# A change to a kernel

A Trainium2 kernel in raw Bass. Each change is traced through the code before it is run; then its result is given, and at the end why.

## The inputs

From the reference program:

~~~python
D_MODEL = 1024
BATCH = 1
SEQ = 256
DEPTH = 2
N_MIXERS = 2
N_A = (DEPTH + 1) // 2
N_B = DEPTH // 2
SSM_EXPAND = 2
D_INNER = SSM_EXPAND * D_MODEL
SSM_HEAD_DIM = 64
SSM_HEADS = D_INNER // SSM_HEAD_DIM
SSM_GROUPS = 8
SSM_HPG = SSM_HEADS // SSM_GROUPS
SSM_STATE = 128
CONV_K = 4
CONV_DIM = D_INNER + 2 * SSM_GROUPS * SSM_STATE
SSM_IN_DIM = D_INNER + CONV_DIM + SSM_HEADS
NORM_GROUP = D_INNER // SSM_GROUPS
CHUNK = 128
DT_MIN = 0.001
DT_MAX = 0.1
MLA_HEADS = 16
Q_LORA = 384
KV_LORA = 256
QK_NOPE = 64
QK_ROPE = 32
V_DIM = 64
QK_DIM = QK_NOPE + QK_ROPE
MLA_IN_DIM = Q_LORA + KV_LORA + QK_ROPE
ROPE_THETA = 10000.0
Q_BLOCK = 128
D_FF = 2816
EPS = 1e-6
N_A_LAYERS = DEPTH // 2
N_B_LAYERS = DEPTH - N_A_LAYERS
CONV_WIDTH = 3
N_HEADS = 8
HEAD_DIM = 64
ATT_WIDTH = N_HEADS * HEAD_DIM
RMS_EPS = 1e-6
_drawn_inputs = setup_inputs
def setup_inputs(seed=0):
    out = dict(first_inputs(seed))
    for name, value in second_inputs(seed + 1).items():
        if name != "x":
            out[name + "_2"] = value
    return out
def setup_inputs(seed=0):
    import zlib
    import numpy as np
    out = dict(_drawn_inputs(seed))
    spreads = {}
    factors = {'mla_q_a_norm': 7.234,
     'mla_kv_a_norm': 4.603,
     'mla_q_norm': 7.662,
     'mla_k_norm': 7.533,
     'norm_a_2': 3.686,
     'norm_kv_2': 8.0,
     'norm_b_2': 8.0,
     'norm_f_2': 2.858}
    for name, (base, spread) in spreads.items():
        noise = np.random.default_rng([zlib.crc32(name.encode()), seed]).standard_normal(out[name].shape)
        drawn = base * np.exp(spread * noise) if base else spread * noise
        out[name] = __import__('jax').numpy.asarray(drawn.astype(out[name].dtype))
    for name, factor in factors.items():
        out[name] = (out[name] * factor).astype(out[name].dtype)
    return out
~~~

## The kernel

This version passes the check below. Parts that the changes do not touch are left out, as marked.

~~~python
from contextlib import ExitStack
import numpy as np
import concourse.bass as bass
from concourse import mybir
P = 128
T = 256
TB = T // P
D = 1024
KD = D // P
FF = 2816
KF = FF // P
CW = 256
NC = FF // CW
UNIT = 2048
FIRST = UNIT // 2
RING = 4
DI = 2048
G, R, HP = 8, 4, 64
NH = G * R
# ... lines 20 to 22 left out
QK = NOPE + ROPE
# ... lines 24 to 27 left out
AW = 512
# ... lines 29 to 37 left out
PHASES = ["ffn0", "mamba", "ffn1", "ffn2", "mla", "ffn3", "conv", "stick"]
SSM_NORM, CQ_NORM, NORM_A, NORM_KV, NORM_B = (2 * P + n for n in (32, 48, 53, 61, 69))
def norm_col(i, j):
# ... lines 41 to 52 stand in the diff
    if name[:3] == "ffn":
        return (ffn_norm(int(name[3])),)
    return {"mla": (norm_col(1, 1),)}[name]
def weight_norm(u):
    def first(name):
# ... lines 58 to 65 left out
def unscaled(name):
    return name[:3] == "ffn" or name == "mla"
MAMBA_TURNS = {"dt": 1, "acs": 1, "btok": 1, "xs": 1, "cb": 1, "y": 1, "decay": 0, "state": 0, "g": TB}
SMALLS = 16 * 9
INV_FREQ = (np.float32(1.0) / np.float32(THETA) ** (np.arange(0, ROPE, 2, dtype=np.float32) / np.float32(ROPE)))
WHOLE = 1.5 * 2.0 ** 23
# ... lines 72 to 83 stand in the diff
    return 16 + 4 * s if s < 4 else 4 * (s - 4)
ROUNDS = 12
# ... lines 86 to 113 left out
    for name, first in (("y", 13), ("decay", 12), ("state", 13)):
# ... lines 115 to 118 left out
    last = range(n_u - deep, n_u)
    return [(n, 0) for n in last] + [(n, 1) for n in last]
class Place:
    def __init__(self):
        self.unit = self.split = self.turn = self.high = 0
        self.pair = 0
        self.gate = self.norm = self.sums = self.scaled = 0
        self.square = self.whole = self.pieces = 0
        self.name = self.next = None
    def layers(self):
        for self.name, self.next in zip(PHASES, PHASES[1:] + ["end"]):
            yield self.name
def program(nc, t, out):
# ... lines 132 to 137 stand in the diff
            return ctx.enter_context(nc.semaphore(name))
        def sb(name, shape, dt=F32):
            return ctx.enter_context(nc.sbuf_tensor(name, shape, dt))
        def overlaid(*specs):
            with ExitStack() as inner:
                return [inner.enter_context(nc.sbuf_tensor(*s)) for s in specs]
        decay_rows = nc.dram_tensor("decay_rows", (NH, T), F32).ap()
        raw = sb("raw", [P, RING, UNIT])
        w_hi = sb("w_hi", [P, RING, UNIT], F32R)
        w_lo = sb("w_lo", [P, RING, UNIT], F32R)
        x = sb("x", [P, TB, D])
        xT_hi, xT_lo = overlaid(("xT_hi", [P, KD, T], F32R), ("xT_lo", [P, KD, T], F32R))
        _, t1, _, t2 = overlaid(("_x1", [P, 5 * T], F32), ("t1", [P, 512], F32), ("_x2", [P, 6 * T], F32),
# ... lines 151 to 179 left out
        hT_hi, hT_lo = overlaid(("hT_hi", [P, KF, T], F32R), ("hT_lo", [P, KF, T], F32R))
        BT, CT, Btok, conv, E, xdt, xdtd, state, dtT = overlaid(
# ... lines 182 to 188 left out
        zr1, _, zn0, zr0, _, zn1 = overlaid(
# ... lines 190 to 196 left out
        (sz, _, ys, xsT, off, dtv, dta, dte, dt, ea, dA, nacs, eacs, dend, gss, gms, grs, sz0) = overlaid(
            ("sz", [P, TB, 512], F32), ("_junk", [P, D], F32), ("ys", [P, TB, DI], F32),
            ("xsT", [P, 4, T], F32), ("off", [P, GW], F32), ("dtv", [P, TB, NH], F32), ("dta", [P, TB, NH], F32),
            ("dte", [P, TB, NH], F32), ("dt", [P, TB, NH], F32), ("ea", [P, NH], F32),
            ("dA", [P, TB, NH], F32), ("nacs", [P, TB, NH], F32),
            ("eacs", [P, NH], F32), ("dend", [P, NH], F32), ("gss", [P, TB, G], F32),
# ... lines 203 to 210 left out
        (_, pm, _, pT) = overlaid(
            ("_kv", [P, TB, MH, NOPE + VD + 1], F32), ("pm", [P, 3, 512], F32),
            ("_q1", [P, MH, QK], F32), ("pT", [P, 2, 512], F32))
        (c_sb, g_sb, v_sb, y_sb, _, ct, ft) = overlaid(
            ("c_sb", [P, T], F32), ("g_sb", [P, T], F32), ("v_sb", [P, T], F32), ("y_sb", [P, T], F32),
            ("_xn2", [P, D + TB * D], F32), ("ct", [P, TB, 512], F32), ("ft", [P, 4, T], F32))
        (s_kT, _, s_v, s_qT, s_g, og) = overlaid(
# ... lines 218 to 224 stand in the diff
        sb("region_g", [P, 9024])
        def psum(name, n):
            return ctx.enter_context(nc.psum_tensor(name, [P, n, 512], F32))
        acc = psum("acc", 4)
        tr = psum("tr", 2)
        aux = psum("aux", 2)
# ... lines 231 to 233 left out
        raw_landed = [sem(f"raw_landed{i}") for i in range(RING)]
        hi_ready = sem("hi_ready")
# ... lines 236 to 241 stand in the diff
        tr_read = [sem(f"tr_read{i}") for i in range(2)]
        x_landed = [[sem(f"x_landed{b}{half}") for half in range(2)] for b in range(TB)]
        norms_landed = sem("norms_landed")
        rows_landed = sem("rows_landed")
        cols_ready = sem("cols_ready")
# ... lines 247 to 257 left out
        dve_chain = sem("dve_chain")
# ... lines 259 to 317 left out
        block = ctx.enter_context(nc.Block())
        def bank(p, b):
            return acc[:, 2 * (p % 2) + b, :]
# ... lines 321 to 324 left out
        def acc_free(inst, p, b, n=1):
            inst.then_inc(acc_read[2 * (p % 2) + b], n)
        def turn_done(eng, k, more=0):
            eng.wait_ge(tr_read[k % 2], k // 2 + 1 + more)
        def turn_free(inst, k):
            inst.then_inc(tr_read[k % 2], 1)
# ... lines 331 to 346 left out
        def heads(ap, n):
            return ap.rearrange("p (r l) -> p r l", r=n)
# ... lines 349 to 369 left out
        row_tiles = [(0, 48), (1, 128), (2, NORM_B + 8 - 2 * P), (3, 24)]
        @block.sync
        def _(sp):
# ... lines 373 to 376 left out
            def load(u, pieces, lap=None):
                if lap is not None:
                    sp.wait_ge(lo_ready, lap + (u - RING + 1))
                elif u >= RING:
                    sp.wait_ge(lo_ready, u - RING + 1)
                for dst, src in pieces:
                    sp.dma_start(dst, src).then_inc(raw_landed[u % RING], 16)
# ... lines 384 to 388 left out
            def down_unit(f, u, k0):
                dst = raw[:, u % RING, :].rearrange("p (k n) -> p k n", k=2)
                src = matrix(t["ffn_w_down"][f // 2, f % 2])[:, bass.ds(k0, 2), :]
                return [(dst[:, :, 0:512], src[:, :, 0:512]), (dst[:, :, 512:], src[:, :, 512:])]
            def load_gain():
                if c.next in ("mamba", "conv"):
                    row = t["norm_w"][0, 1] if c.next == "mamba" else t["norm_a_2"][0]
                    sp.dma_start(in_gain[:], across(row, D)).then_inc(gain_landed, 16)
            def ffn(f):
# ... lines 398 to 413 left out
                with sp.Fori(0 if u else 1, NC // 2) as i:
                    for j in range(4):
                        load(u + j, up_unit(f, u + j, j % 2, i * (2 * CW) + j // 2 * CW), 4 * i)
                u += 4 * (NC // 2)
                for j in range(2):
# ... lines 419 to 430 stand in the diff
                    src = matrix(w)[:, k:k + per, c0:c0 + width]
                    a = per // 2
                    load(c.unit, [(dst[:, 0:a], src[:, 0:a]), (dst[:, a:], src[:, a:])])
# ... lines 434 to 476 left out
        def _(pe):
            c = Place()
            def product(o, lh, ll, rh, rl, start, stop, skip=False):
                pe.matmul(o, lh, rh, start=start, stop=False, skip_group_check=skip)
                pe.matmul(o, lh, rl, start=False, stop=False, skip_group_check=skip)
                return pe.matmul(o, ll, rh, start=False, stop=stop, skip_group_check=skip)
            def claim(p, b, more=0):
                acc_done(pe, p - 2, b, more)
            def claim_turn(k, more=0):
                if k >= 2:
                    turn_done(pe, k - 2, more)
# ... lines 488 to 535 left out
            def token_unit(u, p, k0, nk, kt, width, lap=0, tbs=(0, 1), source=(xT_hi, xT_lo), at=0, done=True, mark=None,
# ... lines 537 to 542 left out
                for kk in range(nk):
                    for tb in tbs:
                        ts = slice(tb * P, (tb + 1) * P)
# ... lines 546 to 549 left out
                if done:
                    last.then_inc(unit_used, 1)
                elif mark:
                    last.then_inc(mark, 1)
            def feature_unit(u, p, k0, source=(xT_hi, xT_lo), s0=0):
                pe.wait_ge(lo_ready, u + 1)
# ... lines 556 to 563 left out
                last.then_inc(unit_used, 1)
            def feature_tile(u, p, k0, ft, done=False):
                pe.wait_ge(lo_ready, u + 1)
                for kk in range(4):
                    k = k0 + kk
                    w = slice(kk * 512 + ft * P, kk * 512 + ft * P + P)
                    last = product(bank(p, ft // 2)[:, ft % 2 * T:(ft % 2 + 1) * T], w_hi[:, u % RING, w], w_lo[:, u % RING, w],
# ... lines 571 to 582 stand in the diff
                        ready(n)
                    by_columns = c.next in SCALED and (n, tb) == (n_u - 1, 1)
                    steps = [(kk, nh) for kk in range(2) for nh in range(2)]
                    for kk, nh in sorted(steps, key=lambda s: s[1]) if by_columns else steps:
                        k = 2 * n + kk
                        if k == 0:
                            claim(p + tb, nh)
                        w = slice(kk * D + nh * 512, kk * D + nh * 512 + 512)
                        last = product(bank(p + tb, nh), source[0][:, k, ts], source[1][:, k, ts],
                                       w_hi[:, u % RING, w], w_lo[:, u % RING, w],
                                       k == 0, k == k_tiles - 1)
                        if by_columns and (kk, nh) == (1, 0):
                            last.then_inc(columns_done, 1)
                    if tb:
                        last.then_inc(unit_used, 1)
                    elif n == n_u - 1:
# ... lines 599 to 604 stand in the diff
                    part(n, 1)
                for n, tb in tail_parts(n_u, deep):
                    if (n, tb) == (n_u - 1, 1) and c.next != "end":
                        input_turns(c.next, 0)
# ... lines 609 to 620 left out
            def ffn(f):
# ... lines 622 to 648 left out
                def h_turn(k, lap=0):
                    for tb in range(TB):
                        acc_done(pe, p0 + (k - k0), tb, lap)
                    turn([(ft * T + tb * P, h[:, tb, ft * P:(ft + 1) * P])
                          for ft in range(2) for tb in range(TB)], k, lap)
                with pe.Fori(0, NC // 2) as i:
                    for j in range(2):
# ... lines 656 to 659 left out
                        h_turn(k0 + j, i)
                        token_unit(u + 1, p, 4, 4, KD, 512, lap=4 * i)
                c.unit, c.pair, c.turn = u0 + 2 * NC, p0 + NC, k0 + NC
                if f == 0:
# ... lines 664 to 671 stand in the diff
                def gate_part(quarter, tb):
                    half, second = quarter // 2, quarter % 2
                    token_unit(c.unit + half, c.pair, 2 * quarter, 2, KD, 512, tbs=(tb,), at=FIRST * second,
                               done=tb == 1 and second == 1)
                def dt_part(tb):
                    claim(c.pair + 1, tb)
                    if tb == 0:
                        pe.wait_ge(lo_ready, c.unit + 3)
                    slot, ts = (c.unit + 2) % RING, slice(tb * P, (tb + 1) * P)
# ... lines 681 to 684 left out
                    if tb:
                        last.then_inc(unit_used, 1)
# ... lines 687 to 695 left out
                def small(n, only=None):
                    for name, g in mamba_slots(n):
# ... lines 698 to 708 left out
                        elif name == "acs":
# ... lines 710 to 716 left out
                            end = tr[:, k % 2, (TB + 1) * P:(TB + 1) * P + NH]
# ... lines 718 to 734 left out
                        elif name == "cb":
# ... lines 736 to 740 left out
                            if g < G:
                                if g == 0:
                                    pe.wait_ge(conv_done, 4)
                                for tb in range(TB):
                                    ts = slice(tb * P, (tb + 1) * P)
# ... lines 746 to 798 left out
                def block(u, s, tb, k0, nk, first, last, width, source, at=0, stride=None):
                    pe.wait_ge(lo_ready, u + 1)
                    p, b = mla_bank(s)
                    if first:
                        claim(p0 + p, b)
                    stride = stride or width
                    ts = slice(tb * P, (tb + 1) * P)
                    for kk in range(nk):
                        w = slice(kk * stride + at, kk * stride + at + width)
                        inst = product(bank(p0 + p, b)[:, 0:width], source[0][:, k0 + kk, ts], source[1][:, k0 + kk, ts],
                                       w_hi[:, u % RING, w], w_lo[:, u % RING, w],
                                       first and kk == 0, last and kk == nk - 1)
                    return inst
# ... lines 812 to 1123 left out
        def _(act):
            c = Place()
            linked = [0]
            def link(inst):
                linked[0] += 1
                inst.then_inc(act_chain, 1)
# ... lines 1130 to 1136 stand in the diff
                else:
                    act.wait_ge(raw_landed[u % RING], lap * (32 // RING) + landed[u])
                    act.wait_ge(unit_used, lap + (u - RING + 1))
                norm = weight_norm(u)
# ... lines 1141 to 1146 left out
            def split_to(u):
                while c.split < min(u, n_units):
                    split(c.split)
                    c.split += 1
            def high(dst, at, k, scale, last):
                inst = act.activation(dst, tr[:, k % 2, at:at + P], ACT.Copy, scale=scale)
                if last:
                    inst.then_inc(turn_hi, 1)
            def split_first(u, part):
                if part:
                    act.wait_ge(raw_landed[u], 32)
# ... lines 1158 to 1160 left out
                for half in range(n):
                    at = slice(part * FIRST + half * FIRST // n, part * FIRST + (half + 1) * FIRST // n)
                    act.activation(w_hi[:, u, at], raw[:, u, at], ACT.Copy).then_inc(hi_ready if part else first_hi, 1)
# ... lines 1164 to 1212 left out
            def layer_input():
                for tb in range(TB):
# ... lines 1215 to 1221 left out
                    if tb and c.name in SCALED:
                        split_to(c.unit + 3)
# ... lines 1224 to 1232 stand in the diff
                layer_input() if u0 else opening()
                k0 = c.turn
                split_to(u0 + 4)
                act.wait_ge(rstd_ready, c.norm)
                def gate(n, lap=0):
                    act.wait_ge(unit_used, lap * 4 + (u0 + 2 * n + 2))
                    for tb in range(TB):
                        act.activation(sg[:, tb, :], bank(p0 + n, tb)[:, 0:CW], ACT.Silu,
                                       scale=rstd[:, tb:tb + 1]).then_inc(gated, 1)
                def hidden_high(n, at, lap=0):
                    k = k0 + n
# ... lines 1244 to 1264 stand in the diff
                act.wait_ge(unit_used, c.unit + 2)
                for tb in range(TB):
                    acc_free(act.activation(sz0[:, tb, :], bank(c.pair, tb), ACT.Silu), c.pair, tb)
                for tb in range(TB):
                    if tb:
                        act.wait_ge(unit_used, c.unit + 3)
# ... lines 1271 to 1289 left out
                def small(n):
                    slots = []
# ... lines 1292 to 1294 left out
                    for name, g, k in sorted(slots, key=lambda slot: slot[0] != "decay"):
                        if name == "acs":
# ... lines 1297 to 1299 left out
                            sums = tr[:, k % 2, 0:TB * NH].rearrange("p (b n) -> p b n", b=TB)
# ... lines 1301 to 1397 left out
                split_to(u + 5)
# ... lines 1399 to 1405 stand in the diff
                k0 = c.turn
                split_to(u0 + 4)
                act.wait_ge(rstd_ready, c.norm)
                def read_proj(tb, part):
                    p, b = mla_bank(2 * tb + part)
                    at, width = ((0, 512), (512, 160))[part]
                    if tb:
                        act.wait_ge(unit_used, u0 + 2 + part)
                    else:
                        act.wait_ge(mla_part, 1 + part)
                    acc_free(act.activation(proj[:, tb, at:at + width], bank(p0 + p, b)[:, 0:width], ACT.Copy,
                                            scale=rstd[:, tb:tb + 1]), p0 + p, b)
# ... lines 1418 to 1425 left out
                def latent_high(tb):
                    for j in range(5):
                        k = k0 + MLA_TURNS["p", tb, j // 4]
                        if j % 4 == 0:
                            act.wait_ge(turned, k + 1)
# ... lines 1431 to 1467 left out
                def read_turn(kind, tb, quad):
# ... lines 1469 to 1473 left out
                    else:
                        inst = act.activation(kT[0:QK, 4 * quad:4 * quad + 4, tb * P:(tb + 1) * P], src, ACT.Copy,
                                              scale=kcol[0:QK, :])
                    turn_free(inst, k)
                def exps(r):
                    tb, h0, nh = mla_round(r)
# ... lines 1480 to 1578 left out
            def short_conv():
                layer_input()
                for tb in range(TB):
                    if tb:
                        act.wait_ge(unit_used, c.unit + 2)
# ... lines 1584 to 1587 left out
                for f in range(KD + 1):
                    if f == 1:
                        k = c.turn
                        act.wait_ge(turned, k + 1)
# ... lines 1592 to 1596 left out
                    elif f:
                        p = c.pair + f - 1
                        act.wait_ge(unit_used, c.unit + 2 * f)
                        act.wait_ge(y_ready, f - 1)
                        act.activation(c_sb[:], bank(p, 0)[:, T:2 * T], ACT.Copy)
                        act.activation(g_sb[:], bank(p, 1)[:, T:2 * T], ACT.Silu).then_inc(gate_ready, 1)
                    split_to(c.unit + 2 * f + 4)
                    if f:
                        act.wait_ge(y_ready, f)
# ... lines 1606 to 1612 stand in the diff
                    split_to(c.unit + 4)
                    c.unit += 2
                    act.wait_ge(unit_used, c.unit)
# ... lines 1616 to 1643 left out
                act.wait_ge(unit_used, c.unit)
# ... lines 1645 to 1661 left out
                def out_high(j):
                    act.wait_ge(og_ready, j + 1)
                    act.activation(xT_hi[:, j, :], og[:, j % 2, :], ACT.Copy).then_inc(oT_hi_ready, 1)
                for hd in range(SH):
                    weights(hd)
# ... lines 1667 to 1673 stand in the diff
                act.wait_ge(rope_dve, 1)
                act.activation(sin[:], sin[:], ACT.Sin)
# ... lines 1676 to 1678 left out
                act.activation(strict_b[:], strict[:], ACT.Copy).then_inc(masks_ready, 1)
# ... lines 1680 to 1684 left out
            act.wait_ge(cols_ready, 1)
# ... lines 1686 to 1689 left out
        def _(dve):
            c = Place()
            linked = [0]
            def note(inst):
                linked[0] += 1
                inst.then_inc(dve_chain, 1)
                return linked[0]
            def link(inst):
# ... lines 1698 to 1706 stand in the diff
                    for a, b, n in norm:
# ... lines 1708 to 1713 stand in the diff
                    c.split += 1
            def split_half(u, half):
                at = slice(half * UNIT // 2, (half + 1) * UNIT // 2)
# ... lines 1717 to 1719 left out
                if half:
                    inst.then_inc(lo_ready, 1)
                    c.split = u + 1
            def low(dst, hi, at, k, scale, last):
# ... lines 1724 to 1727 left out
            def input_low(name, tb, halves=(0, 1)):
                for half in halves:
                    c.high += 1
                    dve.wait_ge(turn_hi, c.high)
# ... lines 1732 to 1763 left out
            def result(tb):
                dve.wait_ge(rstd_ready, 2 * c.norm + tb + 1)
# ... lines 1766 to 1773 left out
            def last_sums(scale):
                for n, (tb, nh) in enumerate(((0, 0), (0, 1), (1, 0), (1, 1))):
                    if tb:
                        dve.wait_ge(last_half, nh + 1)
                    else:
                        dve.wait_ge(half_done, c.sums)
                    xs = x[:, tb, 512 * nh:512 * (nh + 1)]
                    acc_free(dve.scalar_tensor_tensor(xs, bank(c.pair + tb, nh), scale, xs, ALU.mult, ALU.add),
# ... lines 1782 to 1794 stand in the diff
                             c.pair + tb, nh)
                if c.next == "end":
                    last_sums(scale)
                else:
                    dve.wait_ge(half_done, c.sums)
                    add(0, 0)
                    add(0, 1)
                    if c.next in SCALED:
                        scale_input(c.next, 0)
                        split_to(c.unit + 2)
                        input_low(c.next, 0, (0,))
                        c.pieces += 1
                        dve.wait_ge(columns_done, c.pieces)
                        add(1, 0)
                        dve.wait_ge(unit_used, c.unit)
                        add(1, 1)
                        input_low(c.next, 0, (1,))
                    else:
                        input_low(c.next, 0)
                        dve.wait_ge(unit_used, c.unit)
                        add(1, 0)
                        add(1, 1)
                c.pair += 2
            def ffn(f):
                u0, p0 = c.unit, c.pair
                layer_input() if u0 else opening()
                k0, h0, g0 = c.turn, c.high, c.gate
                split_to(u0 + 4)
                dve.wait_ge(rstd_ready, 2 * c.norm)
                def hidden(n, lap=0):
                    for tb in range(TB):
                        dve.wait_ge(gated, lap * 4 + (g0 + 2 * n + tb + 1))
# ... lines 1827 to 1829 left out
                def hidden_low(n, at, lap=0):
                    k = k0 + n
                    dve.wait_ge(turn_hi, lap * 2 + (h0 + n + 1))
# ... lines 1833 to 1856 stand in the diff
                c.pair += 2
                p0, u0 = c.pair, c.unit
                split_to(u0 + 3)
                def time_steps(k):
                    dve.wait_ge(turned, k + 1)
# ... lines 1862 to 1873 left out
                def small(n, conv_step=None):
                    for name, g in mamba_slots(n):
# ... lines 1876 to 1879 left out
                        elif name == "cb":
                            cb_turn[0] = k
                            dve.wait_ge(turned, k + 1)
# ... lines 1883 to 1981 left out
                split_to(u + 5)
# ... lines 1983 to 1989 stand in the diff
                k0 = c.turn
                split_to(u0 + 4)
                def latent_low(tb):
                    for j in range(5):
                        if j % 4 == 0:
                            c.high += 1
                            dve.wait_ge(turn_hi, c.high)
# ... lines 1997 to 2052 left out
                def tops(r):
                    tb, h0, nh = mla_round(r)
# ... lines 2055 to 2157 left out
            def short_conv():
                layer_input()
                split_to(c.unit + 4)
                for f in range(KD + 1):
                    if f:
                        p = c.pair + f - 1
                        if f == 1:
                            k = c.turn
                            dve.wait_ge(turned, k + 2)
# ... lines 2167 to 2188 left out
                    if f:
                        dve.wait_ge(yT_hi_ready, f)
                        dve.tensor_tensor(hT_lo[:, f - 1, :], y_sb[:], hT_hi[:, f - 1, :].bitcast(F32), ALU.subtract)\
# ... lines 2192 to 2198 stand in the diff
                    split_to(c.unit + 4)
                    c.unit += 2
                    dve.wait_ge(unit_used, c.unit)
# ... lines 2202 to 2211 left out
                def soft(two):
# ... lines 2213 to 2216 left out
                    dve.tensor_tensor(dst, dst, ln, ALU.add).then_inc(zl_ready, 1)
# ... lines 2218 to 2232 left out
                for j in range(SH // 2):
# ... lines 2234 to 2241 left out
                    inst = dve.tensor_tensor(xT_lo[:, j, :], og[:, j % 2, :], xT_hi[:, j, :].bitcast(F32), ALU.subtract)
                    if j < 2:
                        inst.then_inc(oT_lo_ready, 1)
# ... lines 2245 to 2251 stand in the diff
            def rotation():
                dve.wait_ge(small_landed, SMALLS)
# ... lines 2254 to 2267 left out
            def split_first(u, part):
# ... lines 2269 to 2276 left out
                inst.then_inc(lo_ready if part else first_lo, 1)
# ... lines 2278 to 2297 left out
        def _(pool):
            c = Place()
            linked = [0]
            def link(inst):
                linked[0] += 1
                inst.then_inc(pool_chain, 1)
                pool.wait_ge(pool_chain, linked[0])
# ... lines 2305 to 2459 left out
            def stick():
                norm(by_half=(0, 1))
                norm(by_half=(1,))
            run = {"mamba": mamba, "mla": mla, "conv": short_conv, "stick": stick}
            for name in c.layers():
                if name[:3] == "ffn":
# ... lines 2466 to 2472 stand in the diff
       "ssm_conv_b", "ssm_dt_bias", "ssm_a_log", "ssm_d", "ssm_norm_w", "ssm_w_out", "mla_w_in",
# ... lines 2474 to 2489 left out
~~~

## The check

Each version is built for the chip and then run in the instruction-level simulator with its race detector on. The run must end, and the outputs must be finite and agree with the reference within bounds. A version can fail by a data race, a semaphore race, a deadlock, NaN or inf, wrong values, a read of memory that it has not written, or a refusal by the build. The simulator fills memory that was never written with NaN and refuses most reads of bytes that still belong to an earlier tile.

## Change 1, to the kernel above

~~~diff
--- before.py
+++ after.py
@@ -41,12 +41,27 @@
     return 8 * (3 * i + j)
 def ffn_norm(f):
     return norm_col(f // 2, 2 * (f % 2))
-UNITS_OF = {"ffn": [UNIT] * (2 * NC + KF // 2),
+PAIRED = (2, 4, 6, 8)
+DOWN = KF // 2 + len(PAIRED)
+UNITS_OF = {"ffn": [UNIT] * (2 * NC + DOWN),
             "mamba": [UNIT] * 2 + [KD * NH] + [UNIT] * 22 + [UNIT] * 8,
             "mla": [UNIT] * 2 + [KD * 160] + [3 * 512] * 3 + [UNIT] * 2 + [UNIT] * 4,
             "conv": [UNIT] * 16 + [UNIT] * 4,
             "stick": [UNIT] * 4 + [UNIT] * 4 + [UNIT] * 2}
 SCALED = ("mamba", "conv", "stick")
+def down_order(following):
+    return [0, 1, 2, 3, 4, 5, 6, 8, 7, 9, 10] if following in SCALED else list(range(KF // 2))
+def down_unit_at(order, n):
+    at = order.index(n)
+    return at + sum(m in PAIRED for m in order[:at])
+def made_units():
+    made, u = [], 0
+    for name, following in zip(PHASES, PHASES[1:] + ["end"]):
+        if name[:3] == "ffn":
+            order = down_order(following)
+            made += [u + 2 * NC + down_unit_at(order, n) + 1 for n in order if n in PAIRED]
+        u += len(UNITS_OF[name.rstrip("0123")])
+    return made
 def unit_columns():
     return [n for name in PHASES for n in UNITS_OF[name.rstrip("0123")]]
 def input_norms(name):
@@ -72,12 +87,13 @@
 PI = float(np.float32(3.14159250))
 TWO_PI = (6.28125, 1.93500518798828125e-3, 3.0199159819e-7)
 def landed_counts():
-    counts, slots = [], [0] * RING
+    counts, slots, made = [], [0] * RING, made_units()
     for name in PHASES:
         n = UNITS_OF[name.rstrip("0123")]
         for k in range(len(n)):
             slot = len(counts) % RING
-            slots[slot] += 64 if name == "conv" and k < 2 * KD else 32
+            if len(counts) not in made:
+                slots[slot] += 64 if name == "conv" and k < 2 * KD else 32
             counts.append(slots[slot])
     return counts
 def conv_tile(s):
@@ -132,6 +148,7 @@
     cols_of_unit = unit_columns()
     n_units = len(cols_of_unit)
     landed = landed_counts()
+    made = made_units()
     ctx = ExitStack()
     with ctx:
         def sem(name):
@@ -218,7 +235,11 @@
             ("s_kT", [P, 4, T], F32), ("_xn", [P, D + TB * D], F32), ("s_v", [P, TB, AW], F32),
             ("s_qT", [P, 4, T], F32), ("s_g", [P, 4, T], F32), ("og", [P, 2, T], F32))
         (f_gain,) = overlaid(("f_gain", [P, D], F32))
-        _, in_gain = overlaid(("_g1", [P, 6 * D], F32), ("in_gain", [P, D], F32))
+        _, s_hi, s_lo = overlaid(("_s1", [P, 22 * P], F32), ("s_hi", [P, NC // 2, 4 * P], F32R),
+                                 ("s_lo", [P, NC // 2, 4 * P], F32R))
+        _, s_sum = overlaid(("_s2", [P, 22 * P + NC // 2 * 4 * P], F32), ("s_sum", [P, NC // 2, 4 * P], F32))
+        (part_sum,) = overlaid(("part_sum", [P, 4, 512], F32))
+        _, in_gain = overlaid(("_g1", [P, 8000], F32), ("in_gain", [P, D], F32))
         (_, rows, causal, strict) = overlaid(
             ("_junk2", [P, 2 * D], F32), ("rows", [P, 4, P], F32),
             ("causal", [P, P], F32), ("strict", [P, P], F32))
@@ -236,6 +257,13 @@
         lo_ready = sem("lo_ready")
         unit_used = sem("unit_used")
         half_done = sem("half_done")
+        t_made = sem("t_made")
+        s_copied = sem("s_copied")
+        s_made = sem("s_made")
+        parts_copied = sem("parts_copied")
+        s_hi_ready = sem("s_hi_ready")
+        s_lo_ready = sem("s_lo_ready")
+        parts_read = sem("parts_read")
         acc_read = [sem(f"acc_read{i}") for i in range(4)]
         turned = sem("turned")
         turn_hi = sem("turn_hi")
@@ -419,12 +447,11 @@
                     load(u + j, up_unit(f, u + j, j, (NC - 1) * CW))
                 u += 2
                 load_gain()
-                with sp.Fori(0, 2) as i:
-                    for j in range(4):
-                        load(u + j, down_unit(f, u + j, i * 8 + 2 * j), 4 * i)
-                for j in range(8, 11):
-                    load(u + j, down_unit(f, u + j, 2 * j))
-                c.unit = u + 11
+                order = down_order(c.next)
+                for n in order:
+                    at = u + down_unit_at(order, n)
+                    load(at, down_unit(f, at, 2 * n))
+                c.unit = u + DOWN
             def whole(w, k_tiles, per, c0, width):
                 for k in range(0, k_tiles, per):
                     dst = raw[:, c.unit % RING, 0:per * width].rearrange("p (k n) -> p k n", k=per)
@@ -571,12 +598,16 @@
                                    xT_hi[:, k, :], xT_lo[:, k, :], k == 0 and ft % 2 == 0, k == KD - 1, skip=True)
                 if done:
                     last.then_inc(unit_used, 1)
-            def sum_units(source, k_tiles, ready, middle=lambda: None):
+            def sum_units(source, k_tiles, ready, middle=lambda: None, order=None, paired=None):
                 u0, p, n_u = c.unit, c.pair, k_tiles // 2
+                order = order or list(range(n_u))
                 c.unit += n_u
+                if paired:
+                    c.unit += len(PAIRED)
                 c.pair += 2
-                def part(n, tb):
-                    u = u0 + n
+                def part(at, tb):
+                    n = order[at]
+                    u = u0 + (down_unit_at(order, n) if paired else n)
                     ts = slice(tb * P, (tb + 1) * P)
                     if tb == 0:
                         pe.wait_ge(lo_ready, u + 1)
@@ -599,6 +630,9 @@
                         last.then_inc(half_done, 1)
                 deep = 3 if c.next in SCALED else 2
                 for n in range(n_u - deep):
+                    if paired and order[n] in PAIRED:
+                        paired(order[n], u0 + down_unit_at(order, order[n]), p)
+                        continue
                     part(n, 0)
                     if n == 0:
                         middle()
@@ -664,8 +698,44 @@
                     pe.wait_ge(rows_landed, 16 * (len(row_parts) - 1))
                     for tile in row_tiles[1:]:
                         turn_rows(*tile)
+                c.turn += 2
+                def seven(n, u, p):
+                    first, last = n == PAIRED[0], n == PAIRED[-1]
+                    kq, kp = k0 + NC, k0 + NC + 1
+                    def rows(kk, tb):
+                        ts = slice(tb * P, (tb + 1) * P)
+                        return hT_hi[:, 2 * n + kk, ts], hT_lo[:, 2 * n + kk, ts]
+                    def row_sum(j):
+                        at = slice(j * P, (j + 1) * P)
+                        return s_hi[:, n // 2, at], s_lo[:, n // 2, at]
+                    def block(v, j):
+                        at = slice(j * 512, (j + 1) * 512)
+                        return w_hi[:, v % RING, at], w_lo[:, v % RING, at]
+                    pe.wait_ge(lo_ready, u + 1)
+                    turn_done(pe, k0 + n)
+                    pe.wait_ge(s_lo_ready, f * (NC // 2) + n // 2 + 1)
+                    if first and f == 0:
+                        pe.wait_ge(cols_ready, len(row_tiles))
+                    elif first:
+                        pe.wait_ge(parts_read, f)
+                    product(aux[:, 0, :], *rows(0, 0), *block(u, 0), first, last)
+                    product(bank(p, 0), *rows(1, 0), *block(u, 2), False, False)
+                    product(bank(p, 1), *row_sum(3), *block(u, 3), False, False).then_inc(unit_used, 1)
+                    pe.wait_ge(lo_ready, u + 2)
+                    product(aux[:, 1, :], *row_sum(2), *block(u + 1, 2), first, last)
+                    if first:
+                        claim_turn(kq)
+                    inst = product(tr[:, kq % 2, :], *row_sum(1), *block(u + 1, 0), first, last)
+                    if last:
+                        inst.then_inc(turned, 1)
+                    if first:
+                        claim_turn(kp)
+                    inst = product(tr[:, kp % 2, :], *row_sum(0), *block(u + 1, 1), first, last)
+                    if last:
+                        inst.then_inc(turned, 1)
+                    product(bank(p + 1, 0), *rows(1, 1), *block(u + 1, 3), False, False).then_inc(unit_used, 1)
                 sum_units((hT_hi, hT_lo), KF, lambda n: turn_done(pe, k0 + n),
-                          middle=lambda: h_turn(k0 + NC - 1))
+                          middle=lambda: h_turn(k0 + NC - 1), order=down_order(c.next), paired=seven)
             def mamba():
                 pe.wait_ge(consts, 9)
                 pe.wait_ge(masks_ready, 1)
@@ -1130,7 +1200,10 @@
                 act.wait_ge(act_chain, linked[0])
             def split(u, lap=None):
                 n = cols_of_unit[u]
-                if lap is None:
+                if u in made:
+                    act.wait_ge(t_made, made.index(u) + 1)
+                    act.wait_ge(unit_used, u - RING + 1)
+                elif lap is None:
                     act.wait_ge(raw_landed[u % RING], landed[u])
                     if u >= RING:
                         act.wait_ge(unit_used, u - RING + 1)
@@ -1224,9 +1297,12 @@
                 if unscaled(c.name):
                     squares_of_x(0)
                     squares_of_x(1)
-            def sums(k_tiles):
-                c.unit += k_tiles // 2
+            def sums(units, parts=None):
+                c.unit += units
                 c.pair += 2
+                if parts:
+                    split_to(c.unit)
+                    parts()
                 split_to(c.unit + (1 if c.next in SCALED else 2))
             def ffn(f):
                 u0, p0 = c.unit, c.pair
@@ -1244,21 +1320,37 @@
                     act.wait_ge(turned, lap * 2 + (k + 1))
                     act.activation(hT_hi[:, bass.ds(at, 2), :].rearrange("p f t -> p (f t)"), tr[:, k % 2, :],
                                    ACT.Copy).then_inc(turn_hi, 1)
+                def row_copy(i):
+                    act.wait_ge(turned, i * 2 + (k0 + 1))
+                    act.activation(s_sum[:, bass.ds(i, 1), 2 * P:].rearrange("p a (b t) -> p (a b) t", b=2),
+                                   heads(tr[:, k0 % 2, :], 4)[:, 1:4:2, :], ACT.Copy).then_inc(s_copied, 1)
+                def row_sums_high(i):
+                    act.wait_ge(s_made, i + (f * (NC // 2) + 1))
+                    act.activation(s_hi[:, bass.ds(i, 1), :].rearrange("p f t -> p (f t)"),
+                                   s_sum[:, bass.ds(i, 1), :].rearrange("p f t -> p (f t)"), ACT.Copy)\
+                        .then_inc(s_hi_ready, 1)
+                def copy_part():
+                    act.wait_ge(turned, c.turn - 1)
+                    act.activation(part_sum[:, 0, :], aux[:, 0, :], ACT.Copy).then_inc(parts_copied, 1)
                 with act.Fori(0, NC // 2) as i:
                     for j in range(2):
                         gate(j, i)
                         for v in range(2):
                             split(u0 + 4 + 2 * j + v, 4 * i)
+                        if j == 0:
+                            row_copy(i)
                         hidden_high(j, i * 4 + 2 * j, i)
+                        if j == 0:
+                            row_sums_high(i)
                 c.split = u0 + 2 * NC + 2
                 gate(NC - 1)
-                split_to(u0 + 2 * NC + 4)
+                split_to(u0 + 2 * NC + 3)
                 hidden_high(NC - 1, 2 * (NC - 1))
-                c.unit, c.pair, c.turn = u0 + 2 * NC, p0 + NC, k0 + NC
+                c.unit, c.pair, c.turn = u0 + 2 * NC, p0 + NC, k0 + NC + 2
                 if f == 0:
                     rotation()
                     act.wait_ge(cols_ready, len(row_tiles))
-                sums(KF)
+                sums(DOWN, copy_part)
             def mamba():
                 layer_input()
                 split_to(c.unit + 5)
@@ -1399,7 +1491,7 @@
                 small(23)
                 split_to(u + 7)
                 small(24)
-                sums(DI // P)
+                sums(DI // P // 2)
             def mla():
                 u0, p0 = c.unit, c.pair
                 layer_input()
@@ -1606,7 +1698,7 @@
                         act.activation(hT_hi[:, f - 1, :], y_sb[:], ACT.Copy).then_inc(yT_hi_ready, 1)
                 c.unit += 2 * KD
                 c.pair += KD
-                sums(KD)
+                sums(KD // 2)
             def stick():
                 layer_input()
                 for n in range(3):
@@ -1667,7 +1759,7 @@
                 for j in range(SH // 2):
                     out_high(j)
                 c.pair += SH // 4
-                sums(AW // P)
+                sums(AW // P // 2)
                 squares_of_x(0)
                 squares_by_half(1)
             def rotation():
@@ -1698,9 +1790,15 @@
                 dve.wait_ge(dve_chain, note(inst))
             def split(u, lap=0):
                 n = cols_of_unit[u]
+                if u + 1 in made:
+                    block_sums(u)
                 dve.wait_ge(hi_ready, u + 1 + lap)
                 norm = weight_norm(u)
-                if norm is None:
+                if u + 1 in made:
+                    for at in (slice(0, 512), slice(2 * 512, 4 * 512)):
+                        inst = dve.tensor_tensor(w_lo[:, u % RING, at], raw[:, u % RING, at],
+                                                 w_hi[:, u % RING, at].bitcast(F32), ALU.subtract)
+                elif norm is None:
                     inst = dve.tensor_tensor(w_lo[:, u % RING, 0:n], raw[:, u % RING, 0:n],
                                              w_hi[:, u % RING, 0:n].bitcast(F32), ALU.subtract)
                 else:
@@ -1708,6 +1806,13 @@
                         inst = dve.scalar_tensor_tensor(w_lo[:, u % RING, a:b], raw[:, u % RING, a:b], col(n),
                                                         w_hi[:, u % RING, a:b].bitcast(F32), ALU.mult, ALU.subtract)
                 inst.then_inc(lo_ready, 1)
+            def block_sums(u):
+                b = raw[:, u % RING, :].rearrange("p (b n) -> p b n", b=4)
+                s = raw[:, (u + 1) % RING, :].rearrange("p (b n) -> p b n", b=4)
+                dve.wait_ge(raw_landed[u % RING], landed[u])
+                link(dve.tensor_tensor(s[:, 0:2, :], b[:, 0:2, :], b[:, 1:4:2, :], ALU.add))
+                link(dve.tensor_tensor(s[:, 2, :], s[:, 0, :], b[:, 3, :], ALU.add))
+                dve.tensor_tensor(s[:, 3, :], s[:, 2, :], b[:, 2, :], ALU.add).then_inc(t_made, 1)
             def split_to(u):
                 while c.split < min(u, n_units):
                     split(c.split)
@@ -1782,13 +1887,16 @@
                              c.pair + tb, nh)
                     if n >= 2:
                         result(n - 2)
-            def sums(k_tiles, scale):
-                c.unit += k_tiles // 2
-                split_to(c.unit + (1 if c.next in SCALED else 2))
+            def sums(units, scale, parts=None):
+                c.unit += units
                 c.sums += 1
                 if c.sums == 1:
                     for landed_x in x_landed[0] + x_landed[1]:
                         dve.wait_ge(landed_x, 16)
+                if parts:
+                    split_to(c.unit)
+                    parts()
+                split_to(c.unit + (1 if c.next in SCALED else 2))
                 def add(tb, nh):
                     xs = x[:, tb, 512 * nh:512 * (nh + 1)]
                     acc_free(dve.scalar_tensor_tensor(xs, bank(c.pair + tb, nh), scale, xs, ALU.mult, ALU.add),
@@ -1833,24 +1941,63 @@
                     turn_free(dve.tensor_tensor(
                         hT_lo[:, bass.ds(at, 2), :].rearrange("p f t -> p (f t)"), tr[:, k % 2, :],
                         hT_hi[:, bass.ds(at, 2), :].rearrange("p f t -> p (f t)").bitcast(F32), ALU.subtract), k)
+                def row_sums(i):
+                    dve.wait_ge(s_copied, i + (f * (NC // 2) + 1))
+                    blocks = heads(tr[:, k0 % 2, :], 4)
+                    s = [s_sum[:, bass.ds(i, 1), at * P:(at + n) * P].rearrange("p a (b t) -> p (a b) t", b=n)
+                         for at, n in ((0, 2), (1, 1), (2, 1), (3, 1), (2, 2))]
+                    link(dve.tensor_tensor(s[0], blocks[:, 0:2, :], s[4], ALU.subtract))
+                    link(dve.tensor_tensor(s[2], s[1], blocks[:, 0:1, :], ALU.subtract))
+                    dve.tensor_tensor(s[3], blocks[:, 2:3, :], s[2], ALU.add).then_inc(s_made, 1)
+                def row_sums_low(i):
+                    dve.wait_ge(s_hi_ready, i + (f * (NC // 2) + 1))
+                    low, full, high = (v[:, bass.ds(i, 1), :].rearrange("p f t -> p (f t)") for v in (s_lo, s_sum, s_hi))
+                    dve.tensor_tensor(low, full, high.bitcast(F32), ALU.subtract).then_inc(s_lo_ready, 1)
+                def add_parts():
+                    k = c.turn - 2
+                    p6, q5, p7 = aux[:, 1, :], tr[:, k % 2, :], tr[:, (k + 1) % 2, :]
+                    def half(v, tb, nh):
+                        xs = x[:, tb, 512 * nh:512 * (nh + 1)]
+                        return dve.scalar_tensor_tensor(xs, v, 0.5, xs, ALU.mult, ALU.add)
+                    dve.wait_ge(turned, k + 2)
+                    dve.wait_ge(parts_copied, f + 1)
+                    v, w, d, e = (part_sum[:, n, :] for n in range(4))
+                    half(v, 0, 0)
+                    first = note(dve.tensor_tensor(v, p6, v, ALU.add))
+                    dve.wait_ge(dve_chain, first)
+                    second = note(dve.tensor_tensor(w, p7, v, ALU.add))
+                    third = note(dve.tensor_tensor(d, q5, v, ALU.subtract))
+                    dve.wait_ge(dve_chain, second)
+                    turn_free(half(w, 1, 0), k + 1)
+                    fourth = note(dve.tensor_tensor(e, q5, w, ALU.subtract))
+                    dve.wait_ge(dve_chain, third)
+                    turn_free(half(d, 0, 1), k)
+                    dve.wait_ge(dve_chain, fourth)
+                    inst = half(e, 1, 1)
+                    inst.then_inc(parts_read, 1)
+                    dve.wait_ge(parts_read, f + 1)
                 with dve.Fori(0, NC // 2) as i:
                     for j in range(2):
                         hidden(j, i)
                         for v in range(2):
                             split(u0 + 4 + 2 * j + v, 4 * i)
+                        if j == 0:
+                            row_sums(i)
                         hidden_low(j, i * 4 + 2 * j, i)
+                        if j == 0:
+                            row_sums_low(i)
                 c.split = u0 + 2 * NC + 2
                 hidden(NC - 1)
-                split_to(u0 + 2 * NC + 4)
+                split_to(u0 + 2 * NC + 3)
                 hidden_low(NC - 1, 2 * (NC - 1))
-                c.unit, c.pair, c.turn = u0 + 2 * NC, p0 + NC, k0 + NC
+                c.unit, c.pair, c.turn = u0 + 2 * NC, p0 + NC, k0 + NC + 2
                 c.high, c.gate = h0 + NC, g0 + 2 * NC
                 if f == 0:
                     for tile in row_tiles[1:]:
                         copy_columns(*tile)
                     rotation()
                     dve.wait_ge(cols_ready, len(row_tiles))
-                sums(KF, 0.5)
+                sums(DOWN, 0.5, add_parts)
             def mamba():
                 layer_input()
                 c.unit += 3
@@ -1983,7 +2130,7 @@
                 small(23)
                 split_to(u + 7)
                 small(24)
-                sums(DI // P, 1.0)
+                sums(DI // P // 2, 1.0)
             def mla():
                 u0, p0 = c.unit, c.pair
                 layer_input()
@@ -2192,7 +2339,7 @@
                             .then_inc(yT_ready, 1)
                 c.unit += 2 * KD
                 c.pair += KD
-                sums(KD, 1.0)
+                sums(KD // 2, 1.0)
             def stick():
                 layer_input()
                 for n in range(3):
@@ -2245,7 +2392,7 @@
                     else:
                         acc_free(inst, pv, j % 2)
                 c.pair += SH // 4
-                sums(AW // P, 1.0)
+                sums(AW // P // 2, 1.0)
             def copy_columns(n, count):
                 dve.wait_ge(cols_turned, n + 1)
                 dve.tensor_copy(cols[:, n, 0:count], aux[:, n == 0, n % 4 * P:n % 4 * P + count]).then_inc(cols_ready, 1)
@@ -2466,7 +2613,7 @@
                     norm()
                     if name == "ffn0":
                         small_loads()
-                    c.turn += 4 + NC
+                    c.turn += 4 + NC + 2
                 else:
                     run[name]()
 INS = ["x", "positions", "norm_w", "ffn_w_gate", "ffn_w_up", "ffn_w_down", "ssm_w_in", "ssm_conv_w",
~~~

### Trace

**Step 1. Hunks in order.**
- Unit tables: `PAIRED`, `DOWN = 15`, `down_order`, `made_units`. `landed_counts` skips made units.
- Region G overlays: `s_hi`, `s_lo`, `s_sum`, `part_sum`. `in_gain` moves to float 8000.
- Seven new semaphores.
- Sync: down loads are unrolled, with none for a made unit.
- PE: `sum_units` takes an order and a `paired` callback. `seven` writes `aux` 0 and 1, `tr` kq and kp, and three acc banks.
- ACT: `split` waits on `t_made`; `row_copy`, `row_sums_high` and `copy_part` are new; the pre-split drops from +4 to +3.
- DVE: `block_sums`, `row_sums`, `row_sums_low`, `add_parts`; `sums` now takes units.
- Pool: `c.turn += 4 + NC + 2`.

**Step 2. Algebra.** A turn holds A11, A21, A12, A22 at blocks 0 to 3 (`ft * T + tb * P`). `row_copy` puts A21, A22 in `s_sum` blocks 2, 3. `row_sums` then gives R0=A11-A21, R1=A21-A22, R2=R1-A11, R3=A12+R2. R2 overwrites A21 only after the linked first op. `block_sums` gives T0=B11+B12, T1=B12+B22, T2=T0+B22, T3=T2+B21.
- v = R2·T2 + A11·B11 = R1·T2 - A11·T1.
- w = v + R0·T1 = A21·B11 - A22·T2. Bank (p+1,0) adds A22·T3, so C21 = A21·B11 + A22·B21.
- d = R1·T0 - v = A11·T1 - R1·B22. Bank (p,1) adds R3·B22, so C12 = A11·B12 + A12·B22.
- e = R1·T0 - w = A21·B12 + A22·B22 = C22.
- C11 = A11·B11 + A12·B21.
All four match, with factor 0.5 on both the parts and the banks.

**Step 3. Unit numbering.** With a SCALED successor, n=0,1,2 sit at +0,+1,+2, made +3; 3 at +4; 4 at +5, made +6; 5 at +7; 6 at +8, made +9; 8 at +10, made +11; 7, 9, 10 at +12, +13, +14. That is 15, as `DOWN` says. The tail of 3 is 7, 9, 10. In plain order the tail of 2 is 9, 10 and 8 sits at +11, made +12. No paired n reaches the tail, and n=0 and n=10 keep `start` and `stop`. The calls `sums(DI // P // 2)` and its kin give the old numbers 8, 4 and 2.

**Step 4. Raw slots.** Could `block_sums(u)` overwrite slot u+1 while ACT reads it? The occupant is unit u-3, and DVE already passed `dve.wait_ge(hi_ready, u + 1 + lap)` for it. Could a DMA hit the made unit early? The load at u+5 waits for `lo_ready` ≥ u+2, the made unit's low part. `raw_landed` gets nothing for a made unit and `landed` agrees. T0 and T2 are linked before use, and ACT reads after `t_made`. The partner's `w_lo` omits only block 1, while `seven` uses blocks 0, 2, 3 of u. Closed.

**Step 5. Turn numbers.** h turns are k0..k0+10, kq=k0+11, kp=k0+12. `claim_turn(kq)` needs turn k0+9 freed and `claim_turn(kp)` turn k0+10. The latter is produced by `middle` after n=0, and DVE frees it in `hidden_low(NC - 1)` before `sums`. ACT's `turned >= c.turn - 1` = k0+12, the count kq brings; DVE's k+2 = k0+13, that of kp. Each bank gets one `turn_free`. PE, ACT, DVE and Pool all advance by two.

**Step 6. Deadlock.** `seven` for n=2 needs units +2 and +3. ACT splits +2 with `unit_used` ≥ 2NC-1 (relative), met before the down part. +3 waits on `t_made`, issued by DVE's `split(+2)` ahead of its `hi_ready` wait. ACT at +14 needs `unit_used` ≥ +11, which the last pair's first half reaches or earlier units do. In the SCALED case +15 needs +12, given by the last pair's second inc. In plain order +16 needs +13, also given by it. Input turns of the next layer wait on kq/kp frees, and those do not depend on the tail. For f=0, `cols_ready` comes from `copy_columns`, and its PE turns precede `sum_units`. No cycle appears.

**Step 7. Row-sum counts.** i runs 0..4. `s_copied`, `s_made`, `s_hi_ready` and `s_lo_ready` each rise once per i, five per ffn, so `i + f * 5 + 1` is exact. PE asks n//2+1, at most 5 for f=0.

**Step 8. Region G.** `s_hi` 2816..5376; `s_lo` 5376..7936; `s_sum` begins at 2816+2560=5376, the same bytes as `s_lo`. Is that a clobber? `row_sums_low` runs elementwise in place after `s_hi_ready`, and ACT's read of `s_sum` precedes that inc. `part_sum` 0..2048 ends where `rows` starts, and `strict` ends at 2816. `in_gain` 8000..9024 ends exactly at `region_g`'s end. `sz0` may overlap it, but it is written after both gate units are used, past the gain reads. The lines placing `h` and `sg` are left out.

**Step 9. `add_parts` operands.** Each op has at most one PSUM tensor, within the Trainium skill's PSUM limit of one PSUM tensor input for VectorE. P1 goes through ACT's copy for this reason. `first`, `second`, `third`, `fourth` are awaited before their readers. `x_landed` waits were moved ahead of the new x writes. The next ffn's first `aux` write waits `parts_read`.

**Step 10. Same-bank reads.** After `row_copy`, ACT goes to `hidden_high`, reading `tr[:, k0 % 2]`, while DVE, released by `s_copied`, reads the same bank in `row_sums`. Nothing orders the two. The Trainium skill's PSUM page says two different engines on one bank and quadrant collide, reads against reads included. On silicon this is a real hazard. Both accesses are reads of settled data, so no value depends on their order in memory terms. Whether the simulator's detector reports read against read is not shown. This stays open.

**Step 11. Access patterns.** `"p a (b t) -> p (a b) t"` on a sliced `s_sum` merges a size-1 `a` whose stride (512) does not equal b·128 for the two-block views. With count 1 it addresses correctly; the builder's handling is unseen. F32R operands are all written as F32R.

**Step 12. Weighing.** Algebra, counts, slots and overlays agree. The chief risk is the unordered ACT/DVE read pair on `tr[k0 % 2]`, followed by left-out overlay placements. The riskiest new write is `block_sums` into slot u+1, closed by the earlier `hi_ready` wait and the load's `lo_ready` wait. The forecast is a pass, with a data race as the alternative.

Verdict before the run: it passes the check (chance of passing: 68 in 100).

### Result

The version failed with a data race.

~~~text
PsumBankConflict: PSUM bank conflict (core 0): DVE READ(tr) and the earlier Activation READ(tr) both use PSUM bank 4, partitions 0-31, and nothing orders them: the earlier instruction is Activation instruction #35 and engine DVE is only synchronized with Activation instructions through #34.
Prior Instruction I-6677 : ACT Activation out=[dt.float32r@hT_hi_set:R[Activation_tmp_6675][[5632, 128], [1, 512]]] in=[dt.float32@tr_set:[[1024, 128], [1, 512]], 0, 1, 0] func=ActivationFunctionType.Copy  update:S[turn_hi]++1
Current Instruction I-8304 : DVE TensorTensor out=[dt.float32@s_sum_set:R[DVE_tmp_8315][[2560, 128], [1, 256]]] in=[dt.float32@tr_set:[[1024, 128], [1, 256]], dt.float32@s_sum_set:R[DVE_tmp_8311][[2560, 128], [1, 256]]] op=AluOpType.subtract  update:S[dve_chain]++1
~~~

## Trying a fix

Step 10 found it: DVE's first `row_sums` subtract meets `hidden_high` (#35, `turn_hi`) on bank 4; `s_copied` orders only #34. DVE needs that turn's `turn_hi`. Separately, `link` inside `Fori` waits on a fixed `dve_chain` count, stale after lap 0; a semaphore counted per lap is needed.

~~~diff
--- before.py
+++ after.py
@@ -260,4 +260,5 @@
         t_made = sem("t_made")
         s_copied = sem("s_copied")
+        s_chain = sem("s_chain")
         s_made = sem("s_made")
         parts_copied = sem("parts_copied")
@@ -1944,9 +1945,12 @@
                 def row_sums(i):
                     dve.wait_ge(s_copied, i + (f * (NC // 2) + 1))
+                    dve.wait_ge(turn_hi, i * 2 + (h0 + 1))
                     blocks = heads(tr[:, k0 % 2, :], 4)
                     s = [s_sum[:, bass.ds(i, 1), at * P:(at + n) * P].rearrange("p a (b t) -> p (a b) t", b=n)
                          for at, n in ((0, 2), (1, 1), (2, 1), (3, 1), (2, 2))]
-                    link(dve.tensor_tensor(s[0], blocks[:, 0:2, :], s[4], ALU.subtract))
-                    link(dve.tensor_tensor(s[2], s[1], blocks[:, 0:1, :], ALU.subtract))
+                    dve.tensor_tensor(s[0], blocks[:, 0:2, :], s[4], ALU.subtract).then_inc(s_chain, 1)
+                    dve.wait_ge(s_chain, i * 2 + (f * 2 * (NC // 2) + 1))
+                    dve.tensor_tensor(s[2], s[1], blocks[:, 0:1, :], ALU.subtract).then_inc(s_chain, 1)
+                    dve.wait_ge(s_chain, i * 2 + (f * 2 * (NC // 2) + 2))
                     dve.tensor_tensor(s[3], blocks[:, 2:3, :], s[2], ALU.add).then_inc(s_made, 1)
                 def row_sums_low(i):
~~~

In lap i, `turn_hi` reaches h0 + 2i + 1 when `hidden_high(0)` ends, and ACT reaches it without needing `s_made`, so the new wait cannot deadlock. `s_chain` rises by two per lap, ten per ffn, matching its waits, and `dve_chain` again agrees with `linked`. One more semaphore is used. Overlays in left-out lines, or an aux reader there, may still hide a second fault, so a pass is only moderately likely. Chance of passing: 66 in 100.

The patched version failed with a data race.

~~~text
RaceCondition: Single-core race (core 0)
WRITE(raw) without proper synchronization with prior op READ(raw) which is DVE instruction #125, but this WRITE is only synchronized with DVE instructions through #124.
Prior Instruction I-8452 : DVE TensorTensor wait:S[hi_ready]>=28 out=[dt.float32r@w_lo_set+6144:[[8192, 128], [1, 512]]] in=[dt.float32@raw_set+6144:[[8192, 128], [1, 512]], dt.float32@w_hi_set+6144:[[8192, 128], [1, 512]]] op=AluOpType.subtract 
Current Instruction I-8459 : DVE TensorTensor wait:S[raw_landed2]>=256 out=[dt.float32@raw_set+6144:[[8192, 128], [1, 1024]]] in=[dt.float32@raw_set+4096:[[8192, 128], [1, 1024]], dt.float32@raw_set+4608:[[8192, 128], [1024, 2], [1, 512]]] op=AluOpType.add  update:S[dve_chain]++1
~~~

### A second try, on top of the first

The run no longer shows the bank 4 conflict, so the first fault is gone and a hidden one shows. `split(27)` halves its subtract; only the second carries `lo_ready`. The first is DVE #125, reading raw slot 3 (offset 6144). `block_sums(30)` writes slot 3 for made unit 31, synchronized only through #124. Step 4 was wrong that the `hi_ready` wait suffices: it covers ACT's reads, not DVE's own, and DVE queue order does not count. The writer needs the low part of unit u-3, `lo_ready` at u-2, here 28; one wait in `block_sums` covers all pairs. A like pair stands in `add_parts`: `half(v, 0, 0)` reads `v` and the next add overwrites it unwaited, so that read gets `link` too.

~~~diff
--- before.py
+++ after.py
@@ -1809,4 +1809,5 @@
                 inst.then_inc(lo_ready, 1)
             def block_sums(u):
+                dve.wait_ge(lo_ready, u - RING + 2)
                 b = raw[:, u % RING, :].rearrange("p (b n) -> p b n", b=4)
                 s = raw[:, (u + 1) % RING, :].rearrange("p (b n) -> p b n", b=4)
@@ -1967,5 +1968,5 @@
                     dve.wait_ge(parts_copied, f + 1)
                     v, w, d, e = (part_sum[:, n, :] for n in range(4))
-                    half(v, 0, 0)
+                    link(half(v, 0, 0))
                     first = note(dve.tensor_tensor(v, p6, v, ALU.add))
                     dve.wait_ge(dve_chain, first)
~~~

The low part of unit u-3 is issued earlier on DVE and raises `lo_ready` to u-2, so the wait is met without help from later work and orders both halves of that split. The added link raises `dve_chain` and `linked` together, outside any hardware loop. Other same-engine overwrites in the printed additions have waits between them. What remains is left-out overlay placement around `part_sum` and `s_hi`, and later phases not yet reached by a run. Chance of passing: 66 in 100.

The patched version passed the check.

The run confirms that both conflicts are gone, at the check only, since the patched version was not run on a chip. The patch cures the fault; DVE's first `row_sums` subtract gives up its overlap with `hidden_high`. No run tested `s_chain` alone. Try 2 says `split(27)` "halves its subtract"; its slices are `slice(0, 512)` and `slice(2 * 512, 4 * 512)`, 512 and 1024 elements.

## Why change 1 failed

The rule comes from the message and from the Trainium skill's PSUM page: two engines on one bank and quadrant collide, reads against reads included. Before the change, DVE met each h turn in `hidden_low`, after `turn_hi`, so ACT's read had ended.

On a chip the skill page gives error status 1004 and mostly wrong data in colliding reads, so the failure would harm a run whenever the reads overlap.

The second run adds a rule: the check can report an engine's own earlier read, here DVE's, when no wait or explicit drain orders it before that engine overwrites the bytes. Before the change DMAs filled every raw slot, each load that reused a slot behind `lo_ready`, which also covered DVE's read. `block_sums` made DVE itself a writer of a raw slot, without that wait.

The trace in hindsight. Step 10 found the exact pair and said "Nothing orders the two", then left it open because the detector's view of reads was "not shown". Step 12 forecast a pass. The list of failures names a data race without saying whether two reads count, but the cited page includes reads against reads, so the unordered pair should have weighed against a pass.

Step 2 trusted "the linked first op", and step 7 skipped `dve_chain`. `link` takes its target from the Python counter `linked[0]`, while `row_sums` sits in `dve.Fori(0, NC // 2)`. Five trips raise the semaphore ten times, but the counter rises by two. In the failing version, waits from the second trip on are already met, and later targets lag by eight more after each ffn. So step 4's "T0 and T2 are linked before use" and step 9's claim that `first` to `fourth` are awaited are false too: `block_sums` and `add_parts` run after the loop, with targets that are already met. The patched version lacks this fault: `s_chain` waits carry `i * 2`. How the check would report the old waits was not run.

Step 4 closed the slot reuse on `hi_ready`, step 12 called the write closed by that wait and the load's wait, and the second run refuted both. Step 9 asked what each reader waits for, but not whether `half(v, 0, 0)` was done before `first` overwrote `v`.

To carry over. When an engine is given a new access to a PSUM bank, find every access by another engine to the same quadrants of that bank, reads included, and require an order with each. When a chained helper moves into a `Fori`, check that its wait target grows with the trip. When an engine becomes the writer of a buffer, order its own earlier reads of those bytes too.
